# A change to a kernel

A Trainium2 kernel in Tile. Each change is traced through the code before it is run; then its result is given, and at the end why.

## The inputs

From the reference program:

~~~python
D_MODEL = 1024
BATCH = 1
SEQ = 1024
DEPTH = 1
DEC_BATCH = 1
DEC_SEQ = 64
PAST_LEN = 256
CHUNK = 64
N_META = 16
D_MIX = D_MODEL
H_GDN = 4
GDN_DK = 128
GDN_DV = 128
CONV_W = 4
CONV_DIM = H_GDN * (2 * GDN_DK + GDN_DV)
H_MLA = 4
Q_LORA = 384
KV_LORA = 256
DN = 128
DR = 64
DV_MLA = 128
ROPE_BASE = 10000.0
SM_SCALE = (DN + DR) ** -0.5
QB = 128
D_FF = 2816
EPS = 1e-6
L2_EPS = 1e-6
PROJ_SIZES = (CONV_DIM, H_GDN * GDN_DV, H_GDN, H_GDN, Q_LORA, KV_LORA, DR)
N_PROJ = sum(PROJ_SIZES)
kernel_name = 'hymba_gdn_mla_macaron_stream_step'
_drawn_inputs = setup_inputs
def setup_inputs(seed: int = 0) -> dict:
    key = jax.random.key(seed)
    ks = iter(jax.random.split(key, 40))
    f32 = jnp.float32
    nrm = lambda shape, scale: jax.random.normal(next(ks), shape, f32) * scale
    gain = lambda shape: 1.0 + 0.05 * jax.random.normal(next(ks), shape, f32)
    a_log = jnp.log(jax.random.uniform(next(ks), (DEPTH, H_GDN), f32, 1.0, 16.0))
    dt = jnp.exp(jax.random.uniform(next(ks), (DEPTH, H_GDN), f32, np.log(1e-3), np.log(1e-1)))
    dt_bias = dt + jnp.log(-jnp.expm1(-dt))
    return {
        'x_prompt': nrm((BATCH, SEQ, D_MODEL), 1.0),
        'x_sample': nrm((DEC_BATCH, DEC_SEQ, D_MODEL), 1.0),
        'cache_mla_ckv': nrm((DEPTH, DEC_BATCH, N_META + PAST_LEN, KV_LORA), 1.0),
        'cache_mla_krope': nrm((DEPTH, DEC_BATCH, N_META + PAST_LEN, DR), 1.0),
        'state_gdn': nrm((DEPTH, DEC_BATCH, H_GDN, GDN_DK, GDN_DV), GDN_DK ** -0.5),
        'state_conv': nrm((DEPTH, DEC_BATCH, CONV_W - 1, CONV_DIM), 1.0),
        'meta': nrm((N_META, D_MODEL), 1.0),
        'ffn1_norm': gain((DEPTH, D_MODEL)),
        'ffn1_wg': nrm((DEPTH, D_MODEL, D_FF), D_MODEL ** -0.5),
        'ffn1_wu': nrm((DEPTH, D_MODEL, D_FF), D_MODEL ** -0.5),
        'ffn1_wd': nrm((DEPTH, D_FF, D_MODEL), D_FF ** -0.5),
        'mix_norm': gain((DEPTH, D_MODEL)),
        'w_in': nrm((DEPTH, D_MODEL, N_PROJ), D_MODEL ** -0.5),
        'conv_w': nrm((DEPTH, CONV_W, CONV_DIM), CONV_W ** -0.5),
        'a_log': a_log,
        'dt_bias': dt_bias,
        'gdn_norm': gain((DEPTH, GDN_DV)),
        'q_norm': gain((DEPTH, Q_LORA)),
        'kv_norm': gain((DEPTH, KV_LORA)),
        'w_uq': nrm((DEPTH, Q_LORA, H_MLA * (DN + DR)), Q_LORA ** -0.5),
        'w_ukv': nrm((DEPTH, KV_LORA, H_MLA * (DN + DV_MLA)), KV_LORA ** -0.5),
        'w_out': nrm((DEPTH, D_MIX, D_MODEL), D_MIX ** -0.5),
        'ffn2_norm': gain((DEPTH, D_MODEL)),
        'ffn2_wg': nrm((DEPTH, D_MODEL, D_FF), D_MODEL ** -0.5),
        'ffn2_wu': nrm((DEPTH, D_MODEL, D_FF), D_MODEL ** -0.5),
        'ffn2_wd': nrm((DEPTH, D_FF, D_MODEL), D_FF ** -0.5),
        'final_norm': gain((D_MODEL,)),
    }
def setup_inputs(seed=0):
    import zlib
    import numpy as np
    out = dict(_drawn_inputs(seed))
    spreads = {}
    factors = {'gdn_norm': 2.834, 'q_norm': 8.0, 'ffn2_norm': 3.066}
    for name, (base, spread) in spreads.items():
        noise = np.random.default_rng([zlib.crc32(name.encode()), seed]).standard_normal(out[name].shape)
        drawn = base * np.exp(spread * noise) if base else spread * noise
        out[name] = jnp.asarray(drawn.astype(out[name].dtype))
    for name, factor in factors.items():
        out[name] = (out[name] * factor).astype(out[name].dtype)
    return out
~~~

## The kernel

This version passes the check below. Parts that the changes do not touch are left out, as marked.

~~~python
from contextlib import ExitStack
import math
from collections import Counter
import numpy as np
import concourse.bass as bass
import concourse.tile as tile
from concourse import mybir
F32 = mybir.dt.float32
F32R = mybir.dt.float32r
I32 = mybir.dt.int32
AF = mybir.ActivationFunctionType
ALU = mybir.AluOpType
AX = mybir.AxisListType
PSUM = bass.MemoryType.PSUM
DRAM = bass.MemoryType.DRAM
P = 128
DM = 1024
DFF = 2816
NF = DFF // P
NS = 64
NM = 16
NPR = 1024
T_ = NS + NM + NPR
NC = 272
EPS = 1e-6
# ... lines 26 to 29 left out
CH = [(0, 336), (336, 384), (720, 384)]
TT = [(0, 80)] + [(80 + 128 * i, 128) for i in range(8)]
CT = [(0, 1, 2), (3, 4, 5), (6, 7, 8)]
# ... lines 33 to 86 left out
def bank(s):
    return s.ps.tile([P, 512], F32, tag="b", name="bk", bufs=8)
def rsqrt(s, wk, dst, src, n, w, scale, eps, pool=False):
    V, G = s.nc.vector, s.nc.gpsimd
    v = wk.tile([P, w], F32, tag=f"rs_v{w}", name="rs_v", bufs=1)
    r = wk.tile([P, w], F32, tag=f"rs_r{w}", name="rs_r", bufs=1)
    q = wk.tile([P, w], F32, tag=f"rs_q{w}", name="rs_q", bufs=1)
    V.tensor_scalar(v[:n], src, scale, eps, ALU.mult, ALU.add)
    V.tensor_scalar(r[:n].bitcast(I32), v[:n].bitcast(I32), -0.5, 1597463007.0, ALU.mult, ALU.add)
    for i in range(3):
        to = dst if i == 2 else r[:n]
        if pool:
            G.tensor_tensor(q[:n], r[:n], r[:n], ALU.mult)
            G.tensor_tensor(q[:n], q[:n], v[:n], ALU.mult)
            G.tensor_scalar(q[:n], q[:n], -0.5, 1.5, ALU.mult, ALU.add)
            G.tensor_tensor(to, q[:n], r[:n], ALU.mult)
        else:
            V.scalar_tensor_tensor(q[:n], r[:n], -0.5, r[:n], ALU.mult, ALU.mult)
            V.tensor_tensor(q[:n], q[:n], v[:n], ALU.mult)
            V.scalar_tensor_tensor(to, q[:n], 1.5, r[:n], ALU.add, ALU.mult)
def norm_chunk(s, c, X, x, src, free, gain, wk, ready, have=lambda k: lambda: 0.0, mixed=True):
    nc, T = s.nc, s.tasks
    off, w = CH[c]
    V, G = nc.vector, nc.gpsimd
# ... lines 111 to 116 left out
    dg = wk.tile([P, 3, P], F32, tag="dg", name="dg", bufs=CAPS["dg"])
    for gi in range(3):
        V.tensor_scalar(dg[:, gi, :], s.ident, r[:, gi:gi + 1], None, ALU.mult)
    yield "b"
    rb = grab(s)
    for gi, t in enumerate(CT[c]):
        lo, n = TT[t][0] - off, TT[t][1]
# ... lines 124 to 144 left out
def stats(s, c, accs, gain, X, x, wk, ready):
    nc, T = s.nc, s.tasks
    yield 0, "b", lambda: nc.complete(*accs)
    st = grab(s)
    for gi, t in enumerate(CT[c]):
        lo = TT[t][0] - CH[c][0]
# ... lines 151 to 155 left out
def take_in(s, t, src, X, wk, hp, ss, fl, after=(), squares=(), before=()):
    nc, T = s.nc, s.tasks
    c = t // 3
    gi, lo, n = t % 3, TT[t][0] - CH[c][0], TT[t][1]
    yield (0, "xr") + tuple(after)
    T.take("xr")
    pool, tags, size, bufs = (s.wdp, ("wdh", "wdl"), DM, 2) if t % 8 < 4 else (hp, ("hh", "hl"), T_, 3)
    xr = f32(pool.tile([P, size], F32R, tag=tags[t % 2], name="xr", bufs=bufs))[:, :DM]
# ... lines 164 to 175 left out
def take_out(s, c, dst, b, n, h, fl, done):
    nc = s.nc
    if h and c == 0:
        yield 0, fl.wait(0, 1, 2)
# ... lines 180 to 192 left out
def take_norm(s, c, ss, X, x, gain, wk, fl, ready):
    yield 0, fl.wait(*CT[c])
    yield from norm_chunk(s, c, X, x, ss, (), gain, wk, ready, lambda k: fl.wait(*[(t, k // 4) for t in CT[c]]), c > 0)
def final_turn(s, c, h, XG, fl, bs, after=()):
    nc, T = s.nc, s.tasks
    for gi, t in enumerate(CT[c]):
        yield (0, "b", fl.wait(*[("g", c, m) for m in range(4 * h, 4 * h + 4)])) + tuple(after)
        o, n = TT[t]
        lo = o - CH[c][0]
# ... lines 202 to 204 left out
        bs[gi, h] = (b, nc.complete(b))
def final_chunk(s, c, sums, fl, bs, dst, wk, tag, own):
    nc, T = s.nc, s.tasks
    yield 0, "b"
    st = grab(s)
    added = fl.wait(*[("s", c, m) for m in range(1, 8) if m not in own])
    for i, m in enumerate(own + (0,)):
        yield 0, lambda: nc.complete(sums[m]) if m in sums else None, added if not m else lambda: 0.0
        for gi, t in enumerate(CT[c]):
            lo = TT[t][0] - CH[c][0]
# ... lines 215 to 225 left out
    pool, bufs, size, name = s.pools[tag]
    ys = [f32(pool.tile([P, size], F32R, tag=name + g, name="fy", bufs=bufs))[:, :DM] for g in "hl"]
    ys.append(s.wp.tile([P, DM], F32, tag="raw", name="fy", bufs=s.raw_bufs))
    for h in range(2):
        hs = slice(512 * h, 512 * h + 512)
        for gi, t in reversed(list(enumerate(CT[c]))):
# ... lines 232 to 241 left out
    T.free(tag, of=ys[1])
# ... lines 243 to 245 left out
    for dst, src in parts:
        s.nc.sync.dma_start(dst, src)
PASSES = ((0, 0), (0, 1), (1, 0))
def mm3(nc, out, a, b, start, stop):
    for i, (x, y) in enumerate(PASSES):
        nc.tensor.matmul(out, a[x], b[y], start=(start and i == 0), stop=(stop and i == 2))
LATENCY = {"tensor": {"tensor": 0.0, "vector": 0.2, "scalar": 0.2}, "vector": {"vector": 0.13, "scalar": 0.13, "gpsimd": 0.16, "tensor": 0.22},
           "scalar": {"vector": 0.14, "scalar": 0.14, "gpsimd": 0.16, "tensor": 0.24}, "gpsimd": {"vector": 0.08, "scalar": 0.08, "gpsimd": 0.1, "tensor": 0.16}}
class Clock:
    def __init__(self, nc):
        self.nc = nc
        self.at = dict.fromkeys(("tensor", "vector", "scalar", "gpsimd", "sync"), 0.0)
        self.done = {}
        self.used = {}
        self.rings = {}
        self.free = {}
# ... lines 262 to 272 left out
    def lag(self, *tiles):
        return max(0.0, self.complete(*tiles) - self.at["tensor"])
    def complete(self, *tiles):
        return max(self.done[x.tensor.name][0] for x in tiles) + 0.2
    def when(self, have, key):
        def f():
            x = have.get(key)
            return None if x is None else self.complete(*(x if isinstance(x, tuple) else (x,)))
        return f
# ... lines 282 to 330 left out
    def tile(self, shape, dtype, name, tag=None, bufs=1):
        t = self.p.tile(shape, dtype, tag=tag or name, name=name, bufs=bufs)
        self.clock.slot(t, (id(self), tag or name), bufs)
        return t
class Timed:
    def __init__(self, clock, name, eng):
        self.clock, self.name, self.eng = clock, name, eng
# ... lines 338 to 344 left out
class Tasks:
# ... lines 346 to 348 left out
        self.tasks = []
    def add(self, gen, rank):
        i = next((i for i, t in enumerate(self.tasks) if t[0] > rank), len(self.tasks))
        self.tasks.insert(i, [rank, gen, self.clock.at["tensor"], (), ()])
# ... lines 353 to 355 left out
    def free(self, *names, of=None):
        for n in names:
            self.idle[n].append(self.clock.used[of.tensor.name] + 0.2 if of is not None else self.clock.last)
            self.idle[n].sort()
    def ready(self, task):
# ... lines 361 to 396 left out
CAPS = {"sg": 4, "nt": 4, "hf": 2, "h": 3, "wd": 2, "wh": 1, "xr": 8, "ol": 2, "rawh": 1, "dg": 1, "b": 8, "raw": 2, "w": 3, "wz": 1, "wk": 2, "ext": 2, "cv": 2, "u0": 3, "u1": 3, "u2": 3, "zs": 4, "M": 4,
        "hb": 2, "D": 1, "qe": 3, "kt": 3, "bv": 3, "PT": 3, "AT": 2, "Z": 1, "iA": 2, "iB": 2, "X": 2, "Uf": 2, "U": 2, "wT": 2, "us": 2, "on": 1,
        "qt": 2, "tq": 2, "cq": 4, "kn": 2, "att": 5, "pp": 4, "pT0": 3, "pT1": 3, "of": 2}
def grab(s):
    s.tasks.take("b")
    return bank(s)
class Weight:
    def __init__(self, tag, src, a, n, raw="raw"):
        self.tag, self.src, self.a, self.n, self.raw = tag, src, a, n, raw
        self.lo = "vector"
# ... lines 407 to 409 left out
def weights(s, items):
    nc, T = s.nc, s.tasks
    raws = []
    for i, x in enumerate(items):
        while len(raws) < len(items) and (len(raws) < i + 2 or items[len(raws)].raw != "raw"):
# ... lines 415 to 417 left out
            if y.raw == "raw":
                raws.append(s.wp.tile([P, 1024], F32, tag="raw", name="raw", bufs=s.raw_bufs)[:, :y.a * y.n])
            else:
                raws.append(f32(s.fh.tile([P, T_], F32R, tag="hh", name="raw", bufs=CAPS["h"]))[:, :y.a * y.n])
# ... lines 422 to 438 left out
class Flags(dict):
    def add(self, name, t=0.0):
        self[name] = t
    def wait(self, *names):
        return lambda: max(self[n] for n in names) if all(n in self for n in names) else None
# ... lines 444 to 451 left out
def ffn(s, X, xs, W, wk, hp, ready, order, after):
    nc, T = s.nc, s.tasks
    V, A = nc.vector, nc.scalar
    wg, wu, wd = W
    sg, hs, fl = {}, {}, Flags()
# ... lines 457 to 466 left out
    def gated(j, c, b):
        off, w = CH[c]
        yield 0, "hf", lambda: nc.complete(sg[j, c]) if (j, c) in sg else None
        T.take("hf")
        if j not in hs:
            h_tiles(j)
        f = wk.tile([P, 384], F32, tag="hf", name="hf", bufs=CAPS["hf"])
        h, l = [x[:, off:off + w] for x in hs[j]]
        V.tensor_tensor(f[:, :w], b[:, :w], sg[j, c][:, :w], ALU.mult)
        T.free("b", "sg")
        A.copy(h, f[:, :w])
        yield
        V.tensor_tensor(l, f[:, :w], f32(h), ALU.subtract)
        T.free("hf")
        fl.add((j, c), nc.complete(*hs[j]))
    def product(w, c, out, j, last):
        yield 0, "b", split_w(nc, w), ready.wait((c, 0))
        b = grab(s)
        for k in range(8):
            if k:
                yield 0, ready.wait((c, k))
            mm3(nc, b[:, :CH[c][1]], [x[:, k, :] for x in w.w], [x[:, k, :] for x in xs[c]], k == 0, k == 7)
# ... lines 489 to 491 left out
    def passes(bs, ws, movs, first, last):
        for i, (x, y) in enumerate(PASSES):
# ... lines 494 to 497 left out
        bs = [grab(s) for c in range(3)]
# ... lines 499 to 505 left out
    def gu(j, skip=False):
# ... lines 507 to 511 left out
        yield from all_chunks(wu[j], gated, j)
# ... lines 513 to 518 left out
    def down(j):
        for m in range(8):
            yield (0, "b", "b", "b", split_w(nc, wd[j]), split_w(nc, wd[j + 1])) + ((fl.wait(*[(i, c) for i in (j, j + 1) for c in range(3)]),) if not m else ())
# ... lines 522 to 529 left out
    for c in range(3):
        for i, (w, out, j) in enumerate(((wg[0], silu, 0), (wu[0], gated, 0), (wg[1], silu, 1))):
            T.add(product(w, c, out, j, c == 2), 50 + 3 * c + i)
    yield from gu(1, True)
    for j in range(2, NF, 2):
        yield from gu(j)
        yield from down(j - 2)
        if j < NF - 2:
            yield from gu(j + 1)
    j = NF - 2
# ... lines 540 to 542 left out
    for c in order:
        o, w = CH[c]
        yield from product(wg[j + 1], c, silu, j + 1, c == order[-1])
        yield from product(wu[j + 1], c, gated, j + 1, c == order[-1])
        bs = {}
        for i, m in [(i, m) for i in (0, 1) for m in range(4)] + [(i, m) for m in range(4, 8) for i in (0, 1)]:
            if not i:
                yield 0, "b", split_w(nc, wd[j]), fl.wait((j, c))
                bs[m] = grab(s)
            else:
                yield 0, split_w(nc, wd[j + 1]), fl.wait((j + 1, c))
            mm3(nc, bs[m][:, :w], [x[:, m, :] for x in wd[j + i].w], [x[:, o:o + w] for x in hs[j + i]], i == 0, i == 1)
            if i:
# ... lines 556 to 562 stand in the diff
    def __init__(self, px, p):
        self.px, self.p = px, p
        self.h, self.l = {}, {}
    def new(self, k, dtype=F32):
        return self.px.tile([P, 4, F], dtype, tag=f"s{self.p}{k}", name=f"s{self.p}{k}")
    def high(self, nc, i, src, tile=None):
        self.h[i] = tile or self.new(i, F32R)
        nc.scalar.copy(self.h[i], src)
# ... lines 571 to 626 stand in the diff
        for h in (0, 1):
            yield nc.lag(rb), waits(c, h)
            at, dst = src(c, h), raws[2 * i + h]
            for k in range(4):
                V.scalar_tensor_tensor(dst[:, k, :], rb[:, :F], gain[:, 4 * h + k:4 * h + k + 1], at[:, k, :], ALU.mult, ALU.mult)
            if h:
                T.free("b")
            op = (0, 1, 7, 2)[2 * i + h]
# ... lines 635 to 663 stand in the diff
        s.tasks.caps[name] = len(tiles)
        s.tasks.idle[name] = [0.0] * len(tiles)
    def take(self):
        self.s.tasks.take(self.name)
        self.n += 1
        return self.tiles[(self.n - 1) % len(self.tiles)]
def half_loads(s, seq, wg, wu, rings, raw):
    nc = s.nc
    for e, (j, ps) in enumerate(seq):
        for n, w, k in (("rA", wg, 0), ("rL", wu, 0), ("rH", wu, 4)):
            yield 0, n
            t = rings[n].take()
            nc.sync.dma_start(t.rearrange("p (k n) -> p k n", n=P), w[:, k:k + (8 if n == "rA" else 4), j * P:(j + 1) * P])
# ... lines 677 to 683 stand in the diff
            A.copy(h[:, 512 * i:512 * i + 512], x)
        yield nc.lag(h)
        for i, (n, x) in enumerate(zip(names, srcs)):
            o = slice(512 * i, 512 * i + 512)
# ... lines 688 to 695 stand in the diff
            rs = [(raw[e, "rA"], slice(0, 1024))]
            if i:
                yield 0, nc.when(raw, (e, "rL")), nc.when(raw, (e, "rH"))
                rs = [(raw[e, "r" + x], slice(o, o + 512)) for x, o in (("L", 0), ("H", 512))]
            for x, o in rs:
                A.copy(h[:, o], x)
            yield nc.lag(h)
            for x, o in rs:
# ... lines 704 to 734 stand in the diff
        yield nc.lag(h), nc.when(W, (e, "S0"))
        nc.vector.tensor_tensor(l, raw[e, "rH"], f32(h), ALU.subtract)
        W[e, "B1"] = h, l
        T.free("rH")
def plain_steps(s, js, W, x, ready, tmp, hd, done):
    nc, T = s.nc, s.tasks
    V, A = nc.vector, nc.scalar
    hbs = []
    def gated(e, c, bs):
        yield 0, "sg"
        T.take("sg")
        t = tmp.tile([P, 384], F32, tag="sg", name="sg", bufs=CAPS["sg"])[:, :F]
        A.activation(t, bs[0][:, :F], AF.Silu)
        T.free("b")
        yield nc.lag(t), lambda: nc.complete(bs[1]) if len(bs) > 1 else None
        if not c:
            T.take("hb")
            hbs.append(tmp.tile([P, 2 * F], F32, tag="hb", name="hb", bufs=CAPS["hb"]))
        V.tensor_tensor(hbs[e][:, F * c:F * c + F], bs[1][:, :F], t, ALU.mult)
        T.free("b", "sg")
        if c:
            yield nc.lag(hbs[e])
# ... lines 757 to 778 stand in the diff
    last = {"S1": "S", "T0": "T", "A1": "A", "B1": "B"}
    def silu(t, key, fl):
        yield nc.lag(t)
        A.activation(t, t, AF.Silu)
        fl.add(key, nc.complete(t))
    def second(t, u, hb, fl, key):
        yield 0, fl.wait(key)
        V.tensor_tensor(hb[:, F:], t, u, ALU.mult)
        T.free(("sg", "nt")[key[1]], "nt")
        fl.add(("h2", key[1]))
    def first(b, t, hb, fl, p, j):
        yield 0, fl.wait(("g1", p))
        V.tensor_tensor(hb[:, :F], b[:, :F], t, ALU.mult)
        T.free("b", "sg")
        yield 0, fl.wait(("h2", p))
        yield nc.lag(hb)
# ... lines 795 to 801 stand in the diff
                new = name in ("P1", "P5", "P2")
                tag = {"P1": "sg", "P5": "nt", "P6": ("sg", "nt")[p]}.get(name)
                need = ["b"] * new + [tag] * (tag is not None) + ["hb"] * (name == "P7")
                yield (0, *need, ready.wait((p, i)), nc.when(W, (e, op)))
                if new:
                    bs[p, bk] = grab(s)
                b = bs[p, bk]
                w, y = W[e, op], (x[p].h[i], x[p].l[i])
                for k in range(4):
                    for n, (u, v) in enumerate(PASSES):
                        nc.tensor.matmul(b[:, :F], w[u][:, k * P:k * P + P], y[v][:, k, :], start=(new and k + n == 0), stop=(k + n == 5), skip_group_check=not new)
                if tag:
                    T.take(tag)
                    t = sn[p, name] = tmp.tile([P, 384], F32, tag=tag, name="sn", bufs=CAPS[tag])[:, :F]
                    A.copy(t, b[:, :F])
                elif name == "P3":
                    V.tensor_tensor(sn[p, "P6"], b[:, :F], sn[p, "P6"], ALU.add)
                    T.free("b")
                    T.add(silu(sn[p, "P6"], ("g2", p), fl), -1)
                elif name == "P7":
                    V.tensor_tensor(sn[p, "P5"], b[:, :F], sn[p, "P5"], ALU.add)
                    T.take("hb")
                    hbs[p] = tmp.tile([P, 2 * F], F32, tag="hb", name="hb", bufs=CAPS["hb"])
                    T.add(second(sn[p, "P6"], sn[p, "P5"], hbs[p], fl, ("g2", p)), -1)
                elif name == "P2":
                    V.tensor_tensor(sn[p, "P1"], b[:, :F], sn[p, "P1"], ALU.add)
# ... lines 828 to 835 left out
def down_loads(s, wd, slots, W):
    nc, T = s.nc, s.tasks
    raws = []
    def load(j):
        yield 0, "raw"
        T.take("raw")
        raws.append(s.wp.tile([P, 1024], F32, tag="raw", name="raw", bufs=s.raw_bufs))
        nc.sync.dma_start(raws[-1], wd[j * P:(j + 1) * P, :])
    yield from load(0)
    for j in range(NF):
        if j + 1 < NF:
            yield from load(j + 1)
        name, tiles = slots[j]
# ... lines 849 to 851 left out
        nc.scalar.copy(h, raws[j])
        yield nc.lag(h)
        nc.vector.tensor_tensor(l, raws[j], f32(h), ALU.subtract)
        W[j] = tuple(t.rearrange("p (k n) -> p k n", n=P) for t in (h, l))
        T.free("raw")
def inner_loads(s, hd, raw, slots, done, hs):
    nc, T = s.nc, s.tasks
    raws = []
    def load(g):
        yield 0, "ir", done.wait(*[(2 * g + i, p) for i in (0, 1) for p in (0, 1)])
        T.take("ir")
        raws.append(raw(g))
        for i in (0, 1):
            nc.sync.dma_start(raws[g][:, i, :], hd[2 * g + i])
    yield from load(0)
    for g in range(NF // 2):
        if g + 1 < NF // 2:
            yield from load(g + 1)
        name, tiles = slots(g)
# ... lines 871 to 873 left out
        for i in (0, 1):
            nc.scalar.copy(h[:, i, :], raws[g][:, i, :])
            yield nc.lag(h)
            nc.vector.tensor_tensor(l[:, i, :], raws[g][:, i, :], f32(h[:, i, :]), ALU.subtract)
# ... lines 878 to 880 left out
def down(s, R, x4, W, hs, free, last_group, after):
    nc, T = s.nc, s.tasks
# ... lines 883 to 890 left out
    def ready(j):
# ... lines 892 to 913 left out
def start(ctx, tc, cst, vecs, raw_bufs=2, w_bufs=3):
# ... lines 915 to 919 left out
    s.tasks = Tasks(nc, CAPS)
    s.pc = ctx.enter_context(tc.tile_pool(name="const", bufs=1))
    s.wp = ctx.enter_context(Pool(nc, tc.tile_pool(name="wp", bufs=1)))
    s.ps = ctx.enter_context(Pool(nc, tc.tile_pool(name="ps", bufs=8, space=PSUM)))
    s.dram = ctx.enter_context(tc.tile_pool(name="dram", bufs=1, space=DRAM))
    s.ident = s.pc.tile([P, P], F32, name="ident")
    s.ones = s.pc.tile([P, P], F32, name="ones")
    nc.vector.memset(s.ones, 1.0)
    s.vec = s.pc.tile([P, P], F32, name="vec")
    s.at = {}
    r = 0
    for name, ap in vecs:
        s.at[name] = s.vec[:, r:r + ap.shape[0]]
        r += ap.shape[0]
    return s
def start2(s, cst, vecs, wk):
    nc, T = s.nc, s.tasks
# ... lines 937 to 939 left out
    at = 0
# ... lines 941 to 957 left out
    nc, T = s.nc, s.tasks
# ... lines 959 to 975 left out
    nc, T = s.nc, s.tasks
# ... lines 977 to 989 left out
    nc, T = s.nc, s.tasks
# ... lines 991 to 1019 left out
def proj_gates(s, xs, ws, wk, ready):
    nc, T = s.nc, s.tasks
    for t in range(9):
        c = t // 3
        lo, n = TT[t][0] - CH[c][0], TT[t][1]
        for k in range(8):
            if k:
                yield 0, ready.wait((c, k)), split_w(nc, ws[k // 2])
            else:
                yield 0, "b", ready.wait((c, k)), split_w(nc, ws[0])
# ... lines 1030 to 1034 left out
def gate_tile(s, t, n, b, wk):
    nc, T = s.nc, s.tasks
# ... lines 1037 to 1053 left out
    lo = TT[t][0] - CH[t // 3][0]
# ... lines 1055 to 1057 left out
def rope(s, wk, dst, src, t, n, a):
# ... lines 1059 to 1062 left out
    lo, hi = dst[:, :, 0:32], dst[:, :, 32:64]
# ... lines 1064 to 1071 left out
def gates(s, wk, a_log, dt_bias):
    nc, T = s.nc, s.tasks
    gp = s.gp
    V, A = nc.vector, nc.scalar
    def tmp(n, shape=(P, 9, 4)):
        return wk.tile(list(shape), F32, name=n)
    def keep(n, shape=(P, 9, 4)):
        return gp.tile(list(shape), F32, name=n)
# ... lines 1080 to 1118 left out
    fl = lambda ap: ap.rearrange("p a b -> p (a b)")
# ... lines 1120 to 1150 left out
    nc, T = s.nc, s.tasks
# ... lines 1152 to 1177 left out
    nc, T = s.nc, s.tasks
    V = nc.vector
# ... lines 1180 to 1186 left out
        V.tensor_copy(e[:, 0:3], s.at["state"].rearrange("p (r j) -> p r j", r=3)[:, :, j])
# ... lines 1188 to 1238 left out
def gdn_group(s, h, c, got, M, state, wk, outs):
    nc, T = s.nc, s.tasks
    V, G, A = nc.vector, nc.gpsimd, nc.scalar
    off, w = CH[c]
    cst = s.cst
    lo = [TT[t][0] - off for t in CT[c]]
    take, free = T.take, T.free
# ... lines 1246 to 1249 left out
        return wk.tile(list(shape), dt, tag=tag, name=f"{name}g{h}{c}", bufs=bufs)
# ... lines 1251 to 1253 left out
    fl = lambda ap: ap.rearrange("p a b -> p (a b)")
# ... lines 1255 to 1268 left out
    src = s.rows.rearrange("(k r) b -> k r b", k=3)[:, r:r + 3, :].rearrange("k a b -> k (a b)")
# ... lines 1270 to 1351 left out
    bs, qs, sd = tl("bs", [P, 3], bufs=2), tl("qs", [P, 3], bufs=5), tl("sd", [P, 4], bufs=4)
# ... lines 1353 to 1371 left out
    def expand(name, src, tag):
        dst = hold(name, tag=tag)
# ... lines 1374 to 1415 left out
    if c == 0:
        take("M")
        M.append(s.hp.tile([P, P], F32, tag="M", name="M0", bufs=CAPS["M"]))
# ... lines 1419 to 1470 left out
    ss, sq = tl("oss", [P, 3], bufs=4), tl("usq", [P, P])
# ... lines 1472 to 1480 left out
    on = hold("on")
# ... lines 1482 to 1489 left out
    of = fl(tl("of", tag="on"))
# ... lines 1491 to 1497 left out
def store(s, dst, src, tag=None):
# ... lines 1499 to 1501 left out
        s.tasks.free(tag, of=src)
def pair(pool, name, shape, bufs=1):
    return tuple(pool.tile(list(shape), F32R, tag=f"{name}{i}", name=f"{name}{i}", bufs=bufs) for i in "hl")
def put(s, parts, done=None):
    nc = s.nc
    for dst, src, scale in parts:
# ... lines 1508 to 1512 left out
    for dst, src, scale in parts:
# ... lines 1514 to 1521 left out
    nc, T = s.nc, s.tasks
# ... lines 1523 to 1536 left out
def latent_tile(s, wk, t, n, b, gkv, outs):
    nc, T = s.nc, s.tasks
    yield 0, "tq"
    T.take("tq")
    ss = wk.tile([P, 1], F32, tag="ss", name="ss", bufs=3)
# ... lines 1542 to 1552 left out
    for r0, nr, seq, o0 in rows_out(t):
# ... lines 1554 to 1561 left out
def mla_queries(s, pr, q3, wk, ws, cqs, fl):
    nc, T = s.nc, s.tasks
# ... lines 1564 to 1568 left out
    for c in range(3):
        off, w = CH[c]
        for t in CT[c]:
            o, n = TT[t]
            lo = o - off
            yield 0, "b", "qt", split_w(nc, wr), fl.wait((c, 0))
            b = grab(s)
            for k in range(3):
                if k:
                    yield 0, fl.wait((c, k))
# ... lines 1579 to 1590 left out
    nc, T = s.nc, s.tasks
# ... lines 1592 to 1599 left out
def query_split(s, c, k, tk, tag, cqs, fl):
    nc, T = s.nc, s.tasks
# ... lines 1602 to 1604 left out
    yield nc.lag(tk), "cq", fl.wait("pool")
    T.take("cq")
    cqs[c, k] = [x[:, :CH[c][1]] for x in pair(s.mw1, "cq", [P, 384], CAPS["cq"])]
    hi, lo = cqs[c, k]
# ... lines 1609 to 1611 left out
    T.free(tag, of=tk)
    s.loads_left -= 1
    fl.add((c, k), nc.complete(lo))
def query_rope(s, wk, t, b):
    nc, T = s.nc, s.tasks
# ... lines 1617 to 1632 left out
    lo = s.qr[64:P, :, o:o + n]
# ... lines 1634 to 1645 left out
    nc, T = s.nc, s.tasks
# ... lines 1647 to 1677 left out
    nc, T = s.nc, s.tasks
# ... lines 1679 to 1702 left out
    nc, T = s.nc, s.tasks
# ... lines 1704 to 1716 left out
def mla_attend(s, wk, h, t, kv, fl):
    nc, T = s.nc, s.tasks
    V = nc.vector
    take, free = T.take, T.free
    o, n = TT[t]
    pieces = []
# ... lines 1723 to 1738 left out
    yield (0, "pp", "att") + ("b",) * nb + (fl.wait(*want),)
    take("pp", "att")
    wk = wk()
# ... lines 1742 to 1799 left out
    def fetch(i0, b):
        ks = keys[i0:i0 + 4]
        copy = V.tensor_copy if (i0 // 4) % 2 else nc.scalar.copy
# ... lines 1803 to 1832 left out
    of = s.w2.tile([P, 384], F32, tag="of", name="mof", bufs=2)[:, :P]
# ... lines 1834 to 1848 left out
def gdn_tasks(s, got, state_gdn, wk, outs):
    for h in range(H):
        M = []
        for c in range(3):
            s.tasks.add(gdn_group(s, h, c, got[h], M, state_gdn[h], wk, outs), 1 + 3 * h + c)
def out_in(s, c, x, ready, pool, tag, pause=0):
    nc, T = s.nc, s.tasks
    for k in range(8):
        yield pause, s.o_done.wait((c, k)), tag
# ... lines 1858 to 1861 left out
def out_split(s, c, k, o, tag, XH, XL, ready):
# ... lines 1863 to 1868 left out
    ready.add((c, k), nc.complete(XL))
    s.tasks.free(tag, of=o)
# ... lines 1871 to 1873 left out
def out_proj(s, cs, xs, ws, ready, evac, cond):
    nc, T = s.nc, s.tasks
    for m in range(8):
        yield (0, split_w(nc, ws[m]), cond) + ("b",) * len(cs)
        bs = [grab(s) for c in cs]
        for k in range(8):
            if k:
                yield 0, ready.wait(*[(c, k) for c in cs])
            else:
                yield 0, ready.wait(*[(c, 0) for c in cs])
            for i, (x, y) in enumerate(PASSES):
# ... lines 1885 to 1890 left out
def layer_kernel(tc, cst, x_prompt, x_sample, cache_mla_ckv, cache_mla_krope, state_gdn, state_conv, meta,
# ... lines 1892 to 1898 left out
    vecs = [
        ("f1", rows(ffn1_norm)), ("mix", rows(mix_norm)), ("f2", rows(ffn2_norm)), ("fin", rows(final_norm[None, :])), ("qn", rows(q_norm)),
        ("gdn", rows(gdn_norm)), ("conv", conv_w.rearrange("o i (j p) -> (o i j) p", p=P)), ("state", state_conv.rearrange("o b r (j p) -> (o b r j) p", p=P))]
    def x_rows(t):
        if t == 0:
            return [(0, NS, x_sample[0]), (NS, NM, meta)]
        return [(0, P, x_prompt[0, P * (t - 1):P * t, :])]
    def y_rows(t):
        if t == 0:
            return [(0, NS, y_sample[0])]
        return [(0, P, y_prompt[0, P * (t - 1):P * t, :])]
    with ExitStack() as ctx:
        ctx.enter_context(tc.manual_schedule(engines={ET.PE, ET.DVE, ET.Activation, ET.Pool, ET.SP}))
        s = start(ctx, tc, cst, vecs)
        nc, T = s.nc, s.tasks
        def pool(name, side="left"):
            return Pool(nc, tc.tile_pool(name=name, bufs=1, side=side, reuse_waits="tile"))
        class Stack:
            def __init__(self, side):
                self.side, self.open = side, []
            def __call__(self, name):
                self.open.append(pool(name, self.side))
# ... lines 1921 to 1925 left out
        x1 = [s.dram.tile([P, 8, w], F32, name=f"x1_{c}") for c, (_, w) in enumerate(CH)]
        s.oT = [s.dram.tile([P, 8, w], F32, name=f"oT_{c}") for c, (_, w) in enumerate(CH)]
        s.cq = [s.dram.tile([P, 3, w], F32, name=f"cq{c}") for c, (_, w) in enumerate(CH)]
# ... lines 1929 to 1935 left out
        wx, stg, wk = left("wx"), left("stg"), left("tmp")
        x01 = [Halves(right("xs0"), 0), Halves(left("xs1"), 1)]
# ... lines 1938 to 1940 left out
        s.att_left = dict.fromkeys(range(H), 9)
        s.o_left = {(c, h): 3 for c in range(3) for h in range(H)}
        s.o_done, state = Flags(), Flags()
        s.mixing = state.wait("mixing")
        got = {h: {} for h in range(H)}
        s.waste = x01[0].new(13).rearrange("p k t -> p (k t)")[:, :DM]
# ... lines 1947 to 1955 stand in the diff
        def half_of(c, h):
# ... lines 1957 to 1979 stand in the diff
            return nc.lag(x0)
# ... lines 1981 to 1992 stand in the diff
        rings = {n: Ring(s, n, ts) for n, ts in (("A", [wps[2], wps[0]]), ("S", [wps[1]]), ("T", [(wxs[1], wxs[2])]), ("B", [(wxs[0][:, :512], wxs[0][:, 512:])]),
                                                 ("rA", [wxs[3]]), ("rL", [raws[1][:, :512]]), ("rH", [raws[1][:, 512:], raws[0][:, 512:]]), ("rT", [raws[0][:, :512]]))}
        raw, W1, Wd, hs, done = {}, {}, {}, {}, Flags()
        E = len(seq)
        assert E % 2
        def of_w():
# ... lines 1999 to 2002 left out
        slots = [("d" + x, kinds[x]) for x in "wwxwywxwywxwywxwywwwxy"]
        for j, n in enumerate("ASTAB"):
            slots[j] = (n, slots[j][1])
        for n, k in (("dw", 0), ("dx", 0), ("dy", 0), ("ir", 2), ("is", 1), ("ix", 0)):
# ... lines 2007 to 2011 left out
        def pairs(t):
            return t.rearrange("p k t -> p (k t)")[:, :2 * T_].rearrange("p (i t) -> p i t", i=2)
# ... lines 2014 to 2017 left out
        def first_pair_done():
            right.close(1)
            px = state_px[0] = right("xpA")
            T.add(inner_loads(s, hd, lambda g: pairs(big(px, ("XH1", "XL1")[g % 2], CH[1][1], F32)), inner_slots, done, hs), -2)
            for x in "HL":
                t = pairs(big(px, f"X{x}0", CH[0][1], F32))
                for i in (0, 1):
                    nc.sync.dma_start(t[:, i, :], x0[len(x4)])
                    x4.append(t[:, i, :])
        def inner_slots(g):
            if g % 2:
                return "ix", lambda: [pairs(big(state_px[0], f"X{x}0", CH[0][1], F32R)) for x in "HL"]
            return "is", lambda: [pairs(stg.tile([P, 8, F], F32R, tag=f"st{i}", name=f"st{i}")) for i in (0, 1)]
        T.add(half_loads(s, seq, *[w[0].rearrange("(k p) n -> p k n", p=P) for w in (ffn1_wg, ffn1_wu)], rings, raw), -2)
        T.add(half_weights(s, seq, rings, raw, W1), -2)
        T.add(last_weights(s, seq, rings, raw, W1), -2)
        def downs():
            T.take("raw", "raw", "w", "w", "w")
            yield 0, lambda: 0.0 if (E - 1, "T1") in W1 else None
            T.free("raw")
            yield from down_loads(s, ffn1_wd[0], slots, Wd)
        def to_down():
            yield 0, lambda: 0.0 if (E - 1, "B1") in W1 else None
# ... lines 2041 to 2051 left out
        def after1(c, m, b):
            accs.setdefault(c, [])
            def then():
                nc.sync.dma_start(x1[c], X[c])
                state.add(("x1", c))
                T.add(stats(s, c, accs[c], s.at["mix"], X[c], xs[c], wk, n2), -1)
            return resid(s, c, m, b, X[c], accs[c], wk, then, 0.5)
        X = []
        def last_group():
            split_tiles(state_px[0], (0, 1))
            T.free("w", "w", "w")
            T.add(weights(s, wa + sum(wh, []) + wl + wq), -2)
# ... lines 2064 to 2071 stand in the diff
            R = pR.tile([P, 8, T_], F32, name="R")
            s.pools["wh"] = (pR, 1, 784, "wh")
            X.extend(R[:, :, o:o + w] for o, w in CH)
            for m in range(4, 8):
                nc.sync.dma_start(R[:, m, :], x0[m])
            yield from down(s, R, x4, Wd, hs, freed, last_group, after1)
            yield from proj_gates(s, xs, wa, wk, n2)
            for h in range(H):
                yield from head_proj(s, xs, wh[h], h, got[h])
            yield 0, lambda: 0.0 if s.rows is not None else None
# ... lines 2082 to 2088 left out
            s.q3 = s.mq.tile([P, 3, T_], F32R, tag="q3", name="q3")
# ... lines 2090 to 2098 left out
            state.add("attend")
            fl.add("q")
            fl.add("mw3")
        def mix():
            yield 0, lambda: 0.0 if s.gates_left == 0 else None, state.wait(*[("x1", c) for c in range(3)]), n2.wait(*[(c, 7) for c in range(3)])
# ... lines 2104 to 2109 left out
            state.add("mixing")
# ... lines 2111 to 2113 left out
        fl, kv = Flags(), {}
        def latents():
# ... lines 2116 to 2128 left out
            for i in (3, 0, 1, 2):
                tiles = range(3 * i, 3 * i + 3)
                yield 0, fl.wait(*[("c", t) for t in tiles])
# ... lines 2132 to 2139 left out
            state.add("keys")
# ... lines 2141 to 2149 left out
        acc2, sums, bs = {}, {}, {c: {} for c in range(3)}
# ... lines 2151 to 2161 left out
        def squares0():
            yield 0, state.wait("out", *[("o", 0, m) for m in range(8)]), "sg", "sg"
# ... lines 2164 to 2170 left out
        def after2(c, m, b):
# ... lines 2172 to 2178 left out
            def then():
                last = c == order2[-1]
                T.add(final_chunk(s, c, sums[c], fin, bs[c], y_rows, s.fw2, "h" if c == order2[1] else "w", own), -1)
                if not last:
                    for h in range(2):
                        T.add(final_turn(s, c, h, XG, fin, bs[c], (fin.wait(("r", c)),)), 20)
# ... lines 2185 to 2189 left out
        def flow2():
            yield 0, state.wait("keys", "attend"), s.o_done.wait((0, 0), (0, 1), (0, 2), (0, 3))
# ... lines 2192 to 2199 left out
            yield 0, state.wait("out")
            yield from out_proj(s, (1, 2), s.xs2, wo[1], oin, after_o, lambda: 0.0)
            yield from ffn(s, s.X2, s.xs2, W2, s.fw2, s.fh2, n3, order2, after2)
        def after_attention():
# ... lines 2204 to 2211 left out
            for c in (1, 2):
                s.xs2.append(tuple(s.px2.tile([P, 8, CH[c][1]], F32R, name=f"X{x}{c}") for x in "HL"))
                s.X2.append(pX.tile([P, 8, CH[c][1]], F32, name=f"X{c}"))
# ... lines 2215 to 2235 left out
def kernel(**inputs):
# ... lines 2237 to 2240 left out
    for name, a in [("constants", constants())] + [(n, inputs[n]) for n in _INS]:
        a = np.ascontiguousarray(a)
        arrays[f"in_{name}_dram"] = a
        args.append(nc.dram_tensor(f"in_{name}_dram", a.shape, mybir.dt.from_np(a.dtype), kind="ExternalInput").ap())
    for i, shape in enumerate(_OUTS):
        args.append(nc.dram_tensor(f"out_{i}_dram", shape, F32, kind="ExternalOutput").ap())
# ... lines 2247 to 2250 left out
~~~

## The check

Each version is built for the chip and then run in the instruction-level simulator with its race detector on. The run must end, and the outputs must be finite and agree with the reference within bounds. A version can fail by a data race, a semaphore race, a deadlock, NaN or inf, wrong values, a read of memory that it has not written, or a refusal by the build. The simulator fills memory that was never written with NaN and refuses most reads of bytes that still belong to an earlier tile. Tile gives a tile its slot at its first write; tiles of one tag take their slots in the order in which the code first writes them, while other ready work may be reordered; a deadlock over slots is found when the kernel is built. The race detector takes semaphore waits and drains, with what follows from them, as order. Queue order serves between TensorE's matmuls and transposes, except in the row-tile case below; on another engine it does not order a compute instruction's write after an earlier compute instruction's read, whatever the distance. It also counts as data races, when nothing orders them, two engines on one PSUM bank and 32-partition quadrant, reads included; two matmuls from different row tiles of one tiling mode into one bank and quadrant; and two Pool instructions in which different Q7 cores both read or both write the same 16 partitions, the cores being counted from each operand's start partition. A wait on an engine's compute instruction covers its earlier compute instructions. Most reads of SBUF or PSUM bytes last written under another tensor's name are refused, padding included.

## Change 1, to the kernel above

~~~diff
--- before.py
+++ after.py
@@ -556,7 +556,9 @@
                 T.add(after(c, m, bs[m]), -1)
     T.free("wd", "wd", "h", "h")
 F = 276
-FT = [(0, 92), (92, 92), (184, 92)]
+NPL = 5
+def pieces(c):
+    return [(t, max(TT[t][0], F * c), min(sum(TT[t]), F * c + F)) for t in (2 * c, 2 * c + 1, 2 * c + 2)]
 STEPS = (("P1", "A0", 0, "B"), ("P5", "S0", 3, "D"), ("P6", "S1", 4, "B"), ("P3", "T1", 2, "D"),
          ("P7", "T0", 5, "B"), ("P2", "A1", 1, "E"), ("P4", "B1", 6, "B"))
 class Halves:
@@ -571,56 +573,59 @@
     def low(self, eng, i, src, tile=None):
         self.l[i] = tile or self.new(7 + i, F32R)
         eng.tensor_tensor(self.l[i], src, f32(self.h[i]), ALU.subtract)
-def in_rows(s, c, gi, src, xr, dst, ss, fl, rank, before=(), after=()):
-    nc, T = s.nc, s.tasks
-    lo, n = FT[gi]
+def in_rows(s, t, src, xr, dst, ss, fl, rank, before=(), after=()):
+    nc, T = s.nc, s.tasks
+    o, n = TT[t]
     yield (0, *before)
     xr = xr().rearrange("p k t -> p (k t)")[:, :DM]
     for r0, nr, ap in src:
         nc.sync.dma_start(xr[r0:r0 + nr], ap)
     yield (nc.lag(xr), *after)
     def squares(out):
-        nc.scalar.activation(out[:n], xr[:n], AF.Square, accum_out=ss[:n, 3 * (c % 2) + gi:3 * (c % 2) + gi + 1])
-        fl.add((c, gi), nc.complete(ss))
-    if c < 2:
+        nc.scalar.activation(out[:n], xr[:n], AF.Square, accum_out=ss[:n, t:t + 1])
+        fl.add(t, nc.complete(ss))
+    if t < 5:
         squares(s.waste)
     for h in range(2):
         yield 0, "b"
         b = grab(s)
         for k in range(4):
             nc.tensor.transpose(b[:, k * P:k * P + n], xr[:n, (4 * h + k) * P:(4 * h + k + 1) * P], s.ident[:n, :n])
-        T.add(in_out(s, dst(h)[:, :, lo:lo + n], b, n, h, lambda h=h: fl.add((c, gi, h))), rank)
-    if c > 1:
+        to = [(dst(c, h)[:, :, lo - F * c:hi - F * c], lo - o, hi - o) for c in range(4) for i, lo, hi in pieces(c) if i == t]
+        T.add(in_out(s, to, b, h, lambda h=h: fl.add((t, h))), rank)
+    if t > 4:
         yield
         squares(xr)
-    fl.add(("xr", c, gi))
-def in_out(s, dst, b, n, h, done):
+    fl.add(("xr", t))
+def in_out(s, to, b, h, done):
     nc = s.nc
-    (nc.scalar.copy if h else nc.vector.tensor_copy)(dst, b.rearrange("p (k t) -> p k t", k=4)[:, :, :n])
+    for dst, lo, hi in to:
+        (nc.scalar.copy if h else nc.vector.tensor_copy)(dst, b.rearrange("p (k t) -> p k t", k=4)[:, :, lo:hi])
     s.tasks.free("b")
     done()
     return
     yield
-def norm_pair(s, p, ss, src, x, raw, more, gain, wk, waits, ready, spill):
-    nc, T = s.nc, s.tasks
-    V, G = nc.vector, nc.gpsimd
+def norm_pair(s, p, ss, src, x, raw, more, gain, wk, waits, ready, spill, free):
+    nc, T = s.nc, s.tasks
+    V = nc.vector
     raws = None
-    def low(eng, i, src, tile=None):
-        x.low(eng, i, src, tile)
+    def low(i, src, tile=None):
+        x.low(V, i, src, tile)
         ready.add((p, i), nc.complete(x.l[i]))
     for i in (0, 1):
         c = 2 * p + i
         yield 0, waits(c), ready.wait((0, 6)) if p else lambda: 0.0
         r = wk.tile([P, 3], F32, tag="r3", name="r3", bufs=2)
-        rsqrt(s, wk, r, ss[:, 3 * i:3 * i + 3], P, 3, 1.0 / DM, EPS)
+        rsqrt(s, wk, r, ss[:, 2 * c:2 * c + 3], P, 3, 1.0 / DM, EPS)
         yield "b"
         dg = wk.tile([P, 3, P], F32, tag="dg", name="dg", bufs=1)
         for gi in range(3):
             V.tensor_scalar(dg[:, gi, :], s.ident, r[:, gi:gi + 1], None, ALU.mult)
         yield nc.lag(dg)
         rb = grab(s)
-        for gi, (lo, n) in enumerate(FT):
-            nc.tensor.matmul(rb[:, lo:lo + n], s.ones, dg[:, gi, :n], start=True, stop=True)
+        for gi, (t, lo, hi) in enumerate(pieces(c)):
+            o, n = TT[t]
+            nc.tensor.matmul(rb[:, lo - F * c:hi - F * c], s.ones[:n], dg[:n, gi, lo - o:hi - o], start=True, stop=True)
         if p:
             yield spill(c)
         raws = raws or raw()
@@ -635,29 +640,28 @@
             if op < 7 or more:
                 x.high(nc, op, dst, more and op == 7 and more(0))
                 yield nc.lag(dst)
-                low(G if p and h else V, op, dst, more and op == 7 and more(1))
+                low(op, dst, more and op == 7 and more(1))
         if not p:
             spill(c)
     B11, B21, B12, B22 = raws
-    X3, X4 = x.new(13), x.new(5)
+    X3, X4 = x.new(4), x.new(5)
     V.tensor_tensor(X3, B12, B11, ALU.subtract)
     x.high(nc, 3, X3)
-    G.tensor_tensor(X4, B22, X3, ALU.subtract)
-    V.tensor_tensor(B11, B22, B12, ALU.subtract)
-    G.tensor_tensor(B12, B21, X4, ALU.subtract)
     yield nc.lag(X3)
-    low(V, 3, X3)
+    V.tensor_tensor(X4, B22, X3, ALU.subtract)
+    low(3, X3)
+    x.high(nc, 4, X4)
     yield nc.lag(X4)
-    x.high(nc, 4, X4)
-    yield
-    low(V, 4, X4)
-    yield nc.lag(B12)
-    x.high(nc, 5, B11)
-    yield
-    low(V, 5, B11)
-    x.high(nc, 6, B12)
-    yield
-    low(V, 6, B12)
+    V.tensor_tensor(B12, B22, B12, ALU.subtract)
+    V.tensor_tensor(B11, B21, X4, ALU.subtract)
+    low(4, X4)
+    x.high(nc, 5, B12)
+    yield nc.lag(x.h[5])
+    low(5, B12)
+    yield 0, free
+    x.high(nc, 6, B11)
+    yield nc.lag(x.h[6])
+    low(6, B11)
 class Ring:
     def __init__(self, s, name, tiles):
         self.s, self.name, self.tiles, self.n = s, name, tiles, 0
@@ -677,7 +681,7 @@
             raw[e, n] = t
 def half_weights(s, seq, rings, raw, W):
     nc, T = s.nc, s.tasks
-    V, G, A = nc.vector, nc.gpsimd, nc.scalar
+    V, A = nc.vector, nc.scalar
     def split(names, srcs, dst, raws):
         h, l = dst
         for i, (n, x) in enumerate(zip(names, srcs)):
@@ -688,8 +692,8 @@
             V.tensor_tensor(l[:, o], x, f32(h[:, o]), ALU.subtract)
             W[e, n] = h[:, o], l[:, o]
         T.free(*raws)
-    for e in (0, 1):
-        to = rings["ST"[e]]
+    for e in range(NPL):
+        to = rings["TS"[e % 2]]
         yield 0, to.name, nc.when(raw, (e, "rA"))
         for i, n in enumerate("AB"):
             h, l = (rings["A"] if n == "A" else to).take()
@@ -704,31 +708,31 @@
                 V.tensor_tensor(l[:, o], x, f32(h[:, o]), ALU.subtract)
             W[e, n] = h, l
             T.free(*(("rL", "rH") if i else ("rA",)))
-    for e in range(2, len(seq)):
+    for e in range(NPL, len(seq)):
         yield 0, "rT", nc.when(raw, (e, "rA")), nc.when(raw, (e, "rL"))
         a0, a1 = [raw[e, "rA"][:, o:o + 512] for o in (0, 512)]
         b0 = raw[e, "rL"]
         t0 = rings["rT"].take()
-        G.tensor_tensor(t0, a0, b0, ALU.subtract)
+        V.tensor_tensor(t0, a0, b0, ALU.subtract)
         yield 0, "A"
         ah, al = rings["A"].take()
         A.copy(ah, raw[e, "rA"])
         yield nc.lag(ah), nc.when(raw, (e, "rH"))
         b1 = raw[e, "rH"]
-        G.tensor_tensor(b0, b0, b1, ALU.add)
+        V.tensor_tensor(b0, b0, b1, ALU.add)
         V.tensor_tensor(al, raw[e, "rA"], f32(ah), ALU.subtract)
         for i in (0, 1):
             W[e, f"A{i}"] = ah[:, 512 * i:512 * i + 512], al[:, 512 * i:512 * i + 512]
         yield nc.lag(al, b0)
-        G.tensor_tensor(a0, b0, a0, ALU.subtract)
+        V.tensor_tensor(a0, b0, a0, ALU.subtract)
         yield nc.lag(a0), "S"
         yield from split(("S0", "S1"), (b0, a0), rings["S"].take(), ("rL",))
-        G.tensor_tensor(a1, a1, a0, ALU.subtract)
+        V.tensor_tensor(a1, a1, a0, ALU.subtract)
         yield nc.lag(a1), "T"
         yield from split(("T0", "T1"), (t0, a1), rings["T"].take(), ("rT", "rA"))
 def last_weights(s, seq, rings, raw, W):
     nc, T = s.nc, s.tasks
-    for e in range(2, len(seq)):
+    for e in range(NPL, len(seq)):
         yield 0, "B", nc.when(raw, (e, "rH"))
         h, l = rings["B"].take()
         nc.scalar.copy(h, raw[e, "rH"])
@@ -757,22 +761,21 @@
             nc.sync.dma_start(hd[js[e]][:, :2 * F], hbs[e])
             T.free("hb", of=hbs[e])
             done.add((js[e], 0), nc.complete(hbs[e]) + 3.0)
-    for c in (0, 1):
-        for e in (0, 1):
-            bs = []
-            for n in "AB":
-                yield 0, "b", nc.when(W, (e, n))
-                b = grab(s)
-                for k in range(8):
-                    op = (0, 1, 7, 2)[2 * c + k // 4]
-                    if k % 4 == 0:
-                        yield 0, ready.wait((0, op))
-                    mm3(nc, b[:, :F], [w[:, k * P:k * P + P] for w in W[e, n]], (x.h[op][:, k % 4, :], x.l[op][:, k % 4, :]), k == 0, k == 7)
-                bs.append(b)
-                if n == "A":
-                    T.add(gated(e, c, bs), -1)
-            if c:
-                T.free("A", "ST"[e])
+    for c, e in [(0, 0), (0, 1), (1, 0), (1, 1)] + [(c, e) for e in range(2, NPL) for c in (0, 1)]:
+        bs = []
+        for n in "AB":
+            yield 0, "b", nc.when(W, (e, n))
+            b = grab(s)
+            for k in range(8):
+                op = (0, 1, 7, 2)[2 * c + k // 4]
+                if k % 4 == 0:
+                    yield 0, ready.wait((0, op))
+                mm3(nc, b[:, :F], [w[:, k * P:k * P + P] for w in W[e, n]], (x.h[op][:, k % 4, :], x.l[op][:, k % 4, :]), k == 0, k == 7)
+            bs.append(b)
+            if n == "A":
+                T.add(gated(e, c, bs), -1)
+        if c:
+            T.free("A", "TS"[e % 2])
 def half_steps(s, seq, W, x, ready, tmp, hd, done, hooks):
     nc, T = s.nc, s.tasks
     V, A = nc.vector, nc.scalar
@@ -795,7 +798,7 @@
         nc.sync.dma_start(hd[j][:, 2 * F * p:2 * F * p + 2 * F], hb)
         T.free("hb", of=hb)
         done.add((j, p), nc.complete(hb) + 3.0)
-    for e, (j, ps) in list(enumerate(seq))[2:]:
+    for e, (j, ps) in list(enumerate(seq))[NPL:]:
         bs, sn, hbs, fl = {}, {}, {}, Flags()
         for name, op, i, bk in STEPS:
             for p in ps:
@@ -1947,9 +1950,8 @@
         nc.scalar.activation(s.waste[:, 0:1], s.ones[:, 0:1], AF.Silu)
         n1, tin = Flags(), Flags()
         stage = [stg.tile([P, 8, F], F32, tag=f"st{c}", name=f"st{c}") for c in (0, 1)]
-        ss = [wk.tile([P, 6], F32, name=f"ss{p}") for p in (0, 1)]
-        for x in ss:
-            nc.vector.memset(x, 1.0)
+        ss = wk.tile([P, 9], F32, name="ss")
+        nc.vector.memset(ss, 1.0)
         x0 = s.dram.tile([8, P, T_], F32, name="x0")
         hd = [s.dram.tile([P, T_], F32, name=f"hd{j}") for j in range(NF)]
         staged = {}
@@ -1957,23 +1959,14 @@
             if c < 2:
                 return stage[c][:, 4 * h:4 * h + 4, :]
             if (c, h) not in staged:
-                staged[c, h] = x01[1].new({(2, 0): 9, (2, 1): 10, (3, 0): 12, (3, 1): 13}[c, h])
+                staged[c, h] = x01[1].new({(2, 0): 9, (2, 1): 10, (3, 0): 12, (3, 1): 4}[c, h])
             return staged[c, h]
-        def rows_of(o, n):
-            out = []
-            for a, b, ap in ((0, NS, x_sample[0]), (NS, NS + NM, meta), (NS + NM, T_, x_prompt[0])):
-                lo, hi = max(a, o), min(b, o + n)
-                if lo < hi:
-                    out.append((lo - o, hi - lo, ap[lo - a:hi - a, :]))
-            return out
-        xr = [2, 3, 4, 5, 6, 8, 11]
-        for c in range(4):
-            for gi, (o, n) in enumerate(FT):
-                i = 3 * c + gi
-                T.add(in_rows(s, c, gi, rows_of(F * c + o, n), lambda i=i: x01[1].new(xr[i % 7]), lambda h, c=c: half_of(c, h), ss[c // 2], tin, -4 if c < 2 else 8,
-                              (tin.wait(("xr", (i - 7) // 3, (i - 7) % 3)),) if i > 6 else (), (n1.wait((0, 0)),) if c > 1 else ()), -3 if c < 1 else -1.5 if c < 2 else 10 + i)
+        xr = [0, 1, 2, 3, 5, 8, 11]
+        for t in range(9):
+            T.add(in_rows(s, t, x_rows(t), lambda t=t: x01[1].new(xr[t % 7]), half_of, ss, tin, -4 if t < 5 else 8,
+                          (tin.wait(("xr", t - 7)),) if t > 6 else (), (n1.wait((0, 0)),) if t > 4 else ()), -3 if t < 3 else -1.5 if t < 5 else 10 + t)
         def there(c, h=None):
-            return tin.wait(*[(c, gi) if h is None else (c, gi, h) for gi in range(3)])
+            return tin.wait(*[t if h is None else (t, h) for t, lo, hi in pieces(c)])
         def spill(c):
             for h in (0, 1):
                 nc.sync.dma_start(x0[4 * h:4 * h + 4, :, F * c:F * c + F].rearrange("k p t -> p k t"), half_of(c, h))
@@ -1981,12 +1974,12 @@
         def raw_of(p):
             if p:
                 return [stage[c][:, 4 * h:4 * h + 4, :] for c in (0, 1) for h in (0, 1)]
-            return x01[0].new(6), x01[0].new(11), x01[1].new(7), x01[0].new(12)
+            return x01[1].new(7), x01[0].new(11), x01[0].new(6), x01[0].new(12)
         for p in (0, 1):
-            T.add(norm_pair(s, p, ss[p], half_of, x01[p], lambda p=p: raw_of(p), None if p else lambda i: x01[1].new(i, F32R), s.at["f1"], wk, there, n1, spill), 5 + p)
+            T.add(norm_pair(s, p, ss, half_of, x01[p], lambda p=p: raw_of(p), None if p else lambda i: x01[1].new((6, 13)[i], F32R), s.at["f1"], wk, there, n1, spill, state.wait("plain") if p else lambda: 0.0), 5 + p)
         T.add(warm_up(s, lambda: (0, 0) in n1), 1e9)
         T.add(start2(s, cst, vecs, wk), -4)
-        seq = [(j, [0]) for j in range(7)] + [(j, [1]) for j in range(7)] + [(j, [0, 1]) for j in range(7, NF - 2)] + [(j, [p]) for p in (0, 1) for j in (NF - 2, NF - 1)]
+        seq = [(j, [0]) for j in range(NPL)] + [(j, [0, 1]) for j in range(NPL, NF)] + [(j, [1]) for j in range(NPL)]
         wps = [tuple(s.wp.tile([P, 1024], F32R, tag=t, name=t, bufs=3) for t in ("wh", "wl")) for i in range(3)]
         raws = [s.wp.tile([P, 1024], F32, tag="raw", name="raw", bufs=s.raw_bufs) for i in range(2)]
         wxs = [wx.tile([P, 1024], F32R if i < 3 else F32, tag=f"wx{i}", name=f"wx{i}") for i in range(4)]
@@ -2064,8 +2057,9 @@
         def freed(g):
             return ["d" + "wwxwywxwywxwywxwywwwxy"[j] for j in (g, g + 1)] + ["ix" if g // 2 % 2 else "is"]
         def flow():
-            yield from plain_steps(s, (0, 1), W1, x01[0], n1, wk, hd, done)
-            yield from half_steps(s, seq, W1, x01, n1, wk, hd, done, {E - 3: first_pair_done})
+            yield from plain_steps(s, range(NPL), W1, x01[0], n1, wk, hd, done)
+            state.add("plain")
+            yield from half_steps(s, seq, W1, x01, n1, wk, hd, done, {E - NPL - 1: first_pair_done})
             left.close(1)
             split_tiles(right("xp2"), (2,))
             pR = left("R")
~~~

### Trace

1. Diff, in order.
   - `FT` goes; `NPL = 5` and `pieces(c)` map 128-row tiles `TT` onto the four 276-column blocks.
   - `in_rows` works per tile t, with `ss` column t and flags `t`, `(t, h)`, `("xr", t)`; `in_out` copies several pieces from one bank.
   - `norm_pair` reads `ss[:, 2c:2c+3]`, contracts over `n` rows, takes new slots for X3 and X4, swaps the B11/B12 roles, moves Pool work to Vector, and adds `free`.
   - `half_weights`/`last_weights`: plain steps become `range(NPL)`, the rings order becomes "TS", Pool becomes Vector.
   - `plain_steps` runs five groups; `half_steps` starts at `NPL`.
   - Setup: one `ss [P, 9]`, new tags for xr, staged and raws, new `seq`, the hook at `E - NPL - 1`, and `state.add("plain")`.

2. Pieces by hand.
   - c=0: (0,0,80),(1,80,208),(2,208,276).
   - c=1: (2,276,336),(3,336,464),(4,464,552).
   - c=2: (4,552,592),(5,592,720),(6,720,828).
   - c=3: (6,828,848),(7,848,976),(8,976,1104).
   
   Every column is covered once. Tile 2 writes into both stage tiles and tile 4 into stage 1 and `staged[2, h]`. The `ss` columns 2c..2c+2 are exactly tiles 2c..2c+2.

3. Does the scale broadcast stay right? `s.ones[:n]` against `dg[:n, gi, lo - o:hi - o]` contracts n rows (80 or 128), and each output column has one nonzero diagonal entry at row column−o < n. Rows 80..127 of column 0 of `ss` hold the memset 1.0, so `rsqrt` stays finite. The three matmuls have `start=True` on disjoint columns and nothing accumulates, so clearing bits does no harm (the Trainium skill's PSUM page: only bits are cleared, not data). K=80 and K=128 both start at partition 0 and exceed 64 rows, so they do not form separate smaller row tiles.

4. Slots in `x01[0]`, p=0. Raws: B11=s1_7, B21=s0_11, B12=s0_6, B22=s0_12. X3=s0_4, X4=s0_5. Op 7 lies in s1_6 and s1_13.
   - `x.high(nc, 4, X4)` opens s0_4 after `V.tensor_tensor(X4, B22, X3…)` and `low(3, X3)`, X3's last readers.
   - `low(4, X4)` opens s0_11 after B21's last read, in `V.tensor_tensor(B11, B21, X4…)`.
   - `high(5)` opens s0_5 after `low(4, X4)`. `low(5)` opens s0_12 after B22's last read.
   - `high(6)` opens s0_6 after `low(5, B12)`. `low(6)` opens s0_13, `s.waste`, whose squares for t<5 precede `there(1)`.
   
   Each new tile is written after the old tile's last printed access, so the slot wait can be met. Values: op 5 = B22−B12 and op 6 = B21−X4, as before.

5. Slots in `x01[1]`. xr uses 0,1,2,3,5,8,11 (t=7→0, t=8→1); staged 9,10,12,4; raw 7; op 7 in 6 and 13. All 14 tags serve one purpose at a time. For p=1: l0=7 follows `ready.wait((0, 6))`; X3=4 follows the last read of `staged[3, 1]`, including its spill; l2..l5 = 9,10,11,12 follow blocks c=2 and c=3. h6=6 and l6=13 need the slots of op 7 of pair 0, still read by `plain_steps`; `yield 0, free` waits for "plain", added after the last plain matmul. Closed.

6. Can h0 (tag 0) and h1 (tag 1) of p=1 be opened before tiles 7 and 8 have finished with their xr? Block c=2 waits only for tiles 4, 5, 6. If h0 were written first, its ACT copy would wait for tile 7's square, later on ACT: a deadlock. The old list kept tags 0 and 1 out of xr. What stands between: p=1 starts after `(0, 6)`, then needs tile 6's square, `rsqrt`, `dg`, a bank, `yield spill(c)` (the Trainium skill's DMA page gives about 2 µs fixed) and four Vector passes before the copy. Tile 7 has no internal lag beyond its early DMA, its banks and the bare `yield` before its square, so it can be issued in those gaps unless TensorE is held by the main flow, whose rank is left out. The printed lines leave this a schedule-dependent risk, not a failure.

7. Is `staged[2, h]` complete before `spill(2)`? `there(2)` waits for flags from the squares, which for t>4 follow both `T.add(in_out…)` and a bare `yield`. in_out has rank 8 and no wait; in_rows has rank 15 or more, so the copies go first. Tile 4's copies have rank −4 and run far earlier. Closed.

8. Rings for five plain groups. e=0,2,4 use T, e=1,3 use S. The printed wait is `yield 0, to.name` with no "A". For e=2 the T token comes from `T.free("A", "TS"[e % 2])` at (c=1, e=0), which frees A in the same call; likewise e=3 through S. A tiles alternate 0,1,0,1,0, and e=5 takes index 1, freed by e=3. Order and identity agree. T is a pair of 1024-column tiles, wide enough for `k * P` up to 1024.

9. `hb`: `T.take("hb")` has no wait and the cap is 2. Group e=2, c=0 takes the third. The group (1,0) frees one in its gated task, rank −1, while two further groups of 48 matmuls each run before (0,2) needs it; the store and `T.free("hb"…)` are issued by then. e=3 and e=4 are each a further group on. `hbs[e]` indices follow e order. Closed, by distance.

10. `seq`: 5+17+5 = 27 entries, so `assert E % 2` holds. The last entry using p=0 is index 21 = E−NPL−1, where `first_pair_done` closes `xs0`. `inner_loads` waits `done` for both p; j=0..4 get p=1 at e=22..26, and those steps do not depend on the inner loads by any printed wait. e=5 runs both pairs at once; at most three banks per pair leaves room for the single bank that p=1's norm needs.

11. Vector replacing Pool: all operands are SBUF F32 or F32R views, in-place forms use identical addresses, and raw `rA` is overwritten (`a0`) only after its ACT and Vector readers are issued. `ss` as one tile has ACT writing columns 5..8 while Vector reads 0..4; the columns are disjoint, and shared column 4 is only read twice.

12. Weighing. Arithmetic, slots, rings and banks close on printed lines. The riskiest new access is h0/h1 of pair 1 over the xr tiles of t=7 and 8; no flag guards it, only the long chain after `ready.wait((0, 6))` and `yield spill(c)`. If it failed, it would be a deadlock at build. The forecast is a pass, with that reserve.

Verdict before the run: it passes the check (chance of passing: 70 in 100).

### Result

The version passed the check.

## Why change 1 passed

A near version deadlocked:

~~~text
DeadlockException: Deadlock detected!
Tile s06_698 (needed by I-699, InstTensorCopy from kernel.py::341) is waiting for a slot of tag 's06' (without tag= or offset=, a tile's tag is its name) of pool 'xs0' (bufs=1); all of that tag's slots are held by s06_315.
If the tiles on a line above must be live at the same time, raise bufs= for their tag or give some of them another tag.
  line 2241, in kernel: with tile.TileContext(nc) as tc:
~~~

From that version to this one:

~~~diff
--- before.py
+++ after.py
@@ -1975,5 +1975,5 @@
             if p:
                 return [stage[c][:, 4 * h:4 * h + 4, :] for c in (0, 1) for h in (0, 1)]
-            return x01[0].new(6), x01[0].new(11), x01[1].new(7), x01[0].new(12)
+            return x01[1].new(7), x01[0].new(11), x01[0].new(6), x01[0].new(12)
         for p in (0, 1):
             T.add(norm_pair(s, p, ss, half_of, x01[p], lambda p=p: raw_of(p), None if p else lambda i: x01[1].new((6, 13)[i], F32R), s.at["f1"], wk, there, n1, spill, state.wait("plain") if p else lambda: 0.0), 5 + p)
~~~

The easiest break is in `norm_pair` for pair 0, where the raw tiles sit in tags that later operands reuse. `x.high(nc, 6, B11)` passes no tile, so `Halves.high` calls `self.new(6, F32R)`, a tile of tag `s06`, and copies B11 into it.

In the near version the order `x01[0].new(6), x01[0].new(11), x01[1].new(7), x01[0].new(12)` made B11 itself the `s06` tile. The copy then needed a slot held by its own source, which cannot be released before the copy has read it. The message says this: `s06_698`, needed by I-699, waits on `s06_315` with `bufs=1`. That `s06_315` is B11 is likely, by the tag.

The passing line gives B11 = `x01[1].new(7)` and B12 = `x01[0].new(6)`. The holder of `s06` is then B12, last read by `low(5, B12)`, which is issued before `x.high(nc, 6, B11)`. B11's tag is next opened by pair 1's first low half, and pair 1 starts behind `ready.wait((0, 6))`, which is set after `low(6, B11)`.

The old code ended with `x.high(nc, 6, B12)`, with B12 in `x01[1].new(7)`. The change sends B11 to operand 6, so the raw order had to swap with it. The rule comes from the code and the message.

On a chip. No chip run of this version is shown, and a pass in the simulator leaves that open.

The trace in hindsight. The forecast was right. Step 4 decided it: with B11=s1_7 and B12=s0_6 it placed the opening of s0_6 after `low(5, B12)`, which is the point where the near version failed. It did not single this out; step 12 ranked tags 0 and 1 of pair 1 as riskiest.

One step is false. Step 1 says "new slots for X3 and X4"; only X3 moves, from `x.new(13)` to `x.new(4)`, and X4 stays `x.new(5)`.

Step 6 found no flag between `there(2)` (tiles 4, 5, 6) and the xr of tiles 7 and 8. It rested on schedule guesses and an unprinted rank; the pass settles that doubt for this build only. Step 9 closed by distance, and the result supports it.

To carry over. When a change swaps which scratch tile feeds an operand that opens a new tile, check that the new tile's tag (`bufs=1`) is not the tag of its own source, and that the old holder's last read is issued earlier.
